# A change to a kernel

A Trainium2 kernel in raw Bass. Each change is traced through the code before it is run; then its result is given, and at the end why.

## The inputs

From the reference program:

~~~python
D_MODEL = 1024
BATCH = 1
SEQ = 512
DEPTH = 2
CHUNK = 64
N_A_LAYERS = DEPTH // 2
N_B_LAYERS = DEPTH - N_A_LAYERS
MIX_WIDTH = D_MODEL
MEM_TOKENS = 256
MEM_HEADS = 4
MEM_WIDTH = D_MODEL // 4
MEM_HEAD_DIM = MEM_WIDTH // MEM_HEADS
A_WIDTH = MIX_WIDTH - MEM_WIDTH
A_HEADS = 4
A_HEAD_DIM = A_WIDTH // A_HEADS
A_CONV = 4
B_HEAD_DIM = 64
B_HEADS = A_WIDTH // B_HEAD_DIM
B_WIDTH = B_HEADS * B_HEAD_DIM
BAND_CHUNKS = 9
BAND = BAND_CHUNKS * CHUNK
KV_PAD = BAND - CHUNK
MAX_REL = 128
REL_SIZE = MAX_REL + CHUNK
D_FF = ((8 * D_MODEL // 3 + 127) // 128) * 128
FFN_CONV = 3
A_IN = 4 * A_WIDTH + 2 * A_HEADS + MEM_WIDTH
B_IN = B_WIDTH + MEM_WIDTH
EPS = 1e-6
DEPTH_2 = 1
QBLOCK = 128
MIX_WIDTH_2 = D_MODEL
DIFF_HEADS = 4
DIFF_DH = 64
DIFF_VD = 2 * DIFF_DH
FOX_HEADS = 8
FOX_DH = 64
ROPE_THETA = 500000.0
ROPE_DIM = DIFF_DH // 4
D_FF_2 = ((8 * D_MODEL // 3 + 255) // 256) * 256
EPS_2 = 1e-5
NEG = -1e30
DIFF_QK_W = DIFF_HEADS * 2 * DIFF_DH
def setup_inputs(seed=0):
    out = dict(first_inputs(seed))
    for name, value in second_inputs(seed + 1).items():
        if name != "x":
            out[name + "_2"] = value
    return out
def setup_inputs(seed=0):
    import zlib
    import numpy as np
    out = dict(_drawn_inputs(seed))
    spreads = {}
    factors = {'a_conv_b': 5.89,
     'ffn_conv_b': 3.694,
     'norm1_g_2': 3.664,
     'lam_q1_2': 198.712,
     'lam_k1_2': 3.925,
     'lam_q2_2': 24.067,
     'subln_g_2': 14.808,
     'norm2_g_2': 4.481,
     'normf_g_2': 23.194,
     'lam_k2_2': 5.022}
    for name, (base, spread) in spreads.items():
        noise = np.random.default_rng([zlib.crc32(name.encode()), seed]).standard_normal(out[name].shape)
        drawn = base * np.exp(spread * noise) if base else spread * noise
        out[name] = __import__('jax').numpy.asarray(drawn.astype(out[name].dtype))
    for name, factor in factors.items():
        out[name] = (out[name] * factor).astype(out[name].dtype)
    return out
~~~

## The kernel

This version passes the check below. Parts that the changes do not touch are left out, as marked.

~~~python
from contextlib import ExitStack
from functools import partial
import numpy as np
import concourse.bass as bass
from concourse import mybir
F32 = mybir.dt.float32
F32R = mybir.dt.float32r
BF16 = mybir.dt.bfloat16
ALU = mybir.AluOpType
ACT = mybir.ActivationFunctionType
AX = mybir.AxisListType
NEG = -1e30
# ... lines 13 to 23 left out
def ffn_plan(up, upo, gate, gateo, down, idx):
    out = []
    for j0, j1, ks in ((0, 6, ((0, 4), (4, 4), (8, 4))), (6, 11, ((12, 4), (16, 3), (19, 3)))):
        for j in range(j0, j1):
            out.append((gate, idx, 0, 8, gateo + 256 * j, 256))
            out.append((up, idx, 0, 8, upo + 256 * j, 256))
        for mg in range(2):
            for k0, nk in ks:
                out.append((down, idx, k0, nk, 512 * mg, 512))
    return out
def plan():
# ... lines 35 to 37 left out
    u += [("a_w_out", 0, 0, 8, 256 * j, 256) for j in range(4)]
    u += ffn_plan("ffn_w_up", 0, "ffn_w_up", DFF, "ffn_w_down", 0)
    u += [("w_kv", None, 0, 8, 256 * j, 256) for j in range(6)]
    u += [("mem_w_kv", 1, 0, 8, 0, 256), ("mem_w_kv", 1, 0, 8, 256, 256)]
# ... lines 42 to 50 stand in the diff
UNITS = plan()
WOFF = [0]
for _u in UNITS:
    WOFF.append(WOFF[-1] + _u[3] * _u[5])
def columns():
    at, out = 0, {}
    for name, n in [("mix0", 8), ("mix1", 8), ("ffn0", 8), ("ffn1", 8), ("kv", 8), ("final", 8),
                    ("n1", 8), ("n2", 8), ("nf", 8), ("cw", 48), ("cb", 12), ("hg", 6),
# ... lines 59 to 66 left out
def score_order(lay):
    seq = [(x, v[0]) for v in lay for x in (0, 1)]
    at = {t: (L, bi, off) for t, L, bi, off in lay}
    out = []
    for x, t in seq:
        L, bi, off = at[t]
        out.append([x, t, L, (x, bi), off, (x, bi) not in [o[3] for o in out], False])
# ... lines 74 to 76 left out
def pairs_soft(stage):
    ps = []
    def some(kind, n, lay, sink, first):
        for m in range(n):
            ps.append({"kind": kind, "m": m, "lay": lay, "jlay": JF if lay is FULL256 else JL,
                       "sink": (sink, first + m), "p": len(ps), "order": score_order(lay),
# ... lines 83 to 100 left out
OUT_ORDER = {"A": ([6, 7, 0, 1, 2, 3, 5, 4], 5), "B": ([6, 7, 0, 1, 2, 3, 4, 5], 6),
# ... lines 102 to 104 left out
def order():
    steps, done = [], set()
    deferred, waiting, norms, timed = [], [], [], []
    now = {"conv": 0, "unit": 0, "tile": None}
    def put(*x):
        steps.append(x)
    def conv_ahead(end):
        while now["conv"] < min(end, len(UNITS)) and (now["conv"] < NCV or now["conv"] - NCV in done):
            for x in (0, 1):
                put("conv", now["conv"], x)
            now["conv"] += 1
    def take(ahead=2):
        n = now["unit"]
        now["unit"] += 1
        conv_ahead(n + ahead)
        return n
    def run_deferred():
        while deferred:
            put(*deferred.pop(0))
    def sink(*x):
        put(*x)
        if x[0] == "conv_in":
            deferred.append(("silu", x[1], x[2]))
        if x[0] == "gate":
            timed.extend([[1, ("gates_later",)], [2, ("gates_rest",)], [5, ("gate_columns",)], [6, ("m_rows",)]])
        if x[0] == "fg":
            timed.extend([[0, ("fg_later",)], [1, ("fg_rest",)], [3, ("rows",)]])
        if x[0] == "rope":
            deferred.append(("rope_later", x[1], x[2]))
    def tile_done(*x):
        waiting.append(x)
        run_deferred()
        for t in list(timed):
            t[0] -= 1
            if t[0] < 0:
                timed.remove(t)
                put(*t[1])
        if norms:
# ... lines 143 to 148 stand in the diff
    def flush_norms():
        while norms:
            step = norms.pop(0)
            if step:
                put(*step)
    def g_fm(nunits, acts, name, what, N=512, m0=0):
        m = m0
        for _ in range(nunits):
            n = take()
            for c in range(0, UNITS[n][5], 128):
                put("fm", name, m, n, c, acts, N, what)
                now["tile"] = ("lin", name, m)
                if c + 128 >= UNITS[n][5]:
                    done.add(n)
# ... lines 163 to 165 left out
    def g_tm(nunits, acts, name, what, ntt=4, u0=0):
        for un in range(u0, u0 + nunits):
            n = take()
            for t0 in range(0, ntt, 2):
                put("tm", name, t0, un, n, acts, what)
                now["tile"] = ("lin", name, t0, un)
                if t0 + 2 >= ntt:
                    done.add(n)
                tile_done(what, name, t0, un)
                yield
    def fm(*a, **k):
        for _ in g_fm(*a, **k):
            pass
    def tm(*a, **k):
        for _ in g_tm(*a, **k):
            pass
    def fill(gens, n):
        while gens and n > 0:
            try:
                next(gens[0])
                n -= 1
            except StopIteration:
                gens.pop(0)
    def rstd(i, eps):
        norms.extend([None, ("rstd_first", i, eps), ("rstd_second", i)])
    def mem_kv(name, between=None):
        fm(1, "mem" + name, "mk" + name, "mkcp", N=256)
        if between:
# ... lines 194 to 200 stand in the diff
            if before:
                before(p)
            early = p >= 2 and us[p - 2]["kind"] == "diff"
            if p < n:
                put("scores", stage, p)
            if early:
                put("values", stage, p - 2)
                put("od", stage, us[p - 2]["sink"][1], p - 2)
            if p < n:
                for x in (0, 1):
# ... lines 211 to 223 stand in the diff
                put("turn", stage, p - 1, 0)
            fill(gens, second)
            if between:
                between(p)
            if 1 <= p <= n:
                put("turn", stage, p - 1, 1)
            if p < n:
                for x in (0, 1):
                    put("norm_p", stage, p, x)
    opened = []
    def out_first(stage):
        for u in range(2):
            n = take(2 if u == 0 else 1)
            for c in (0, 128):
                put("out_first", stage, 2 * u + c // 128, n, c)
                opened.append((n, c))
                yield
    def out_rest(stage, nrm):
        m = 0
        while opened:
            n, c = opened.pop(0)
            put("out_rest", stage, m, n, c)
            if c:
                done.add(n)
                conv_ahead(n + 3)
            tile_done("res_norm", stage, m, nrm)
            m += 1
        for u in range(2, 4):
            n = take()
            for c in (0, 128):
                put("out_all", stage, m, n, c)
                if c:
                    done.add(n)
                tile_done("res_norm", stage, m, nrm)
                m += 1
    def ffn(i, acts, end):
        put("fence", f"ffn{i}")
        for half, (j0, j1, ks) in enumerate(HALVES):
# ... lines 262 to 267 left out
            for mg in range(2):
                k0 = 0
                for gi, nk in enumerate(ks):
                    n = take()
                    for mi in range(4):
                        put("down", i, half, mg, gi, mi, n, k0, nk)
                        if gi == 2:
                            put("res_ffn", i, half, 4 * mg + mi, hread if half else None)
                    done.add(n)
# ... lines 277 to 283 left out
    now["conv"] = 1
    take()
    put("mk_first", 0)
    done.add(0)
# ... lines 288 to 292 left out
    conv_ahead(4)
# ... lines 294 to 296 left out
    fm(1, "mix0", "gate", "gate")
    fm(1, "mix0", "qmA", "R")
    def qk(j):
        return [g_fm(1, "mix0", "q", "conv_in", m0=2 * j), g_fm(1, "mix0", "k", "conv_in", m0=2 * j)]
    put("lam")
    def vA(j):
        return [g_tm(1, "mix0", "vA", "v", u0=j)]
    gens = qk(0) + vA(0) + qk(1) + vA(1) + qk(2) + vA(2) + [g_fm(3, "mix0", "o", "o")]
    fill(gens, 1)
# ... lines 306 to 313 stand in the diff
            put("m_row", "E", 0)
    soft("A", gens, lambda p: ((1, 2), (2, 1), (1, 2), (1, 0))[p], rows_out)
    put("m_prep", 0)
# ... lines 317 to 320 left out
    put("m_scores", 0)
    put("m_prep", 2)
    fill(gens, 2)
# ... lines 324 to 330 stand in the diff
    put("m_norm", 0)
    put("m_norm", 1)
    for hd in (2, 3):
        put("m_row", "E", hd)
    fill(gens, 1)
    put("m_scores", 2)
# ... lines 337 to 348 stand in the diff
    fill(gens, 99)
    early = [out_first("A")]
    fill(early, 1)
    for t in (3, 5, 4):
        put("gated", t)
    fill(early, 3)
# ... lines 355 to 359 left out
    fm(3, "kv", "kB", "R")
# ... lines 361 to 363 left out
    rd = now["tile"]
    conv_ahead(now["unit"] + 2)
# ... lines 366 to 371 left out
    fm(1, "mix1", "qmB", "R")
    gens = [g_fm(3, "mix1", "qB", "R"), out_first("B")]
    put("fence", "band")
    for h in range(4):
        put("bias", h)
    def next_bias(p):
        if 2 <= p < 6:
            put("bias", 2 * p)
            put("bias", 2 * p + 1)
    soft("B", gens, lambda p: {6: (0, 0), 7: (0, 1), 8: (1, 1), 9: (1, 0)}.get(p, (1, 0)), None, next_bias)
    out_rest("B", "ffn1")
    rstd("ffn1", 60)
# ... lines 384 to 395 stand in the diff
            put("x_final", 4 * j + 2 * i)
            put("x_final", 4 * j + 2 * i + 1)
    run_deferred()
    gens = []
    for j in range(2):
        gens += [g_fm(1, "n1", "fq", "R", m0=2 * j), g_fm(1, "n1", "fk", "R", m0=2 * j),
                 g_tm(1, "n1", "fv", "v", u0=j)]
    put("fence", "fox")
# ... lines 404 to 412 stand in the diff
    def between_C(p):
        places.append(p)
        here = places.count(p) - 1
        for step in after_values.get((p, here), []):
            put(*step)
        if 3 <= p < 7 and here == 0:
# ... lines 419 to 425 stand in the diff
    put("sums_first")
    put("keep", 3)
    put("rstd_first", "last", 61)
# ... lines 429 to 431 left out
    return steps
# ... lines 433 to 436 left out
    def mark(self, engine, kind, *name):
        self.n[kind] = self.n.get(kind, 0) + 1
        self.value[(kind,) + name] = self.n[kind]
        self.latest[engine] = (kind, self.n[kind])
        return self.sems.get(kind), 1
    def at(self, kind, *name):
        if not self.sems:
            return None, 0
        return self.sems[kind], self.value[(kind,) + name]
# ... lines 446 to 455 left out
    def wait_ge(self, sem, value):
        if sem is not None and self.passed.get(sem.name, 0) < value:
            self.passed[sem.name] = value
            self.e.wait_ge(sem, value)
class Dry:
    def _(self, *a, **k):
# ... lines 462 to 464 left out
    affine_select = dma_start = then_inc = wait_ge = _
def program(nc, wall, xt, memt, colsd, biasd, consts, rope, out):
    ctx = ExitStack()
    with ctx:
# ... lines 469 to 471 left out
        at = ev.at
# ... lines 473 to 493 left out
        sq = [place(f"sq{i}", [128, 512]) for i in range(2)]
# ... lines 495 to 524 left out
        acc2 = gg = None
        for i in range(3):
            top[0] = base
            if i == 1:
                acc2 = place("acc2", [128, 512])
# ... lines 530 to 550 left out
        bias = [place(f"bias{i}", [128, 512]) for i in range(4)]
        space["B"] = soft_space("B", 1280)
        top[0] = base_C
        dq, dmL = both("dq", [128, 4, 512], "dqr")
# ... lines 555 to 583 left out
        s_bias = [sem(f"bias{i}") for i in range(4)]
        s_first = [sem(f"first{i}") for i in range(3)] + [s_raw[0]]
# ... lines 586 to 645 left out
        def soft_drain(stage, u, key):
# ... lines 647 to 655 left out
        drains = {"mkcp": "mkv", "mvcp": "mkv", "gate": "gate", "R": "linR", "conv_in": "cvin", "o": "linR",
                  "v": "vev", "g": "fg", "u": "fz", "fg": "fgG", "rope": "ropeU"}
# ... lines 658 to 660 left out
        od_diag = [diag, acc]
        def tensor(e):
            w, mark = Lane(e), partial(ev.mark, "pe")
            turns, drained = list(range(8)), [None] * 8
            def bank(name, drain, hold=False):
                b = turns.pop(0)
                if not hold:
                    turns.append(b)
# ... lines 669 to 682 left out
            def sums(b, src, col0, key):
# ... lines 684 to 686 left out
                mm.then_inc(*mark(*key))
            def spread(what, b, before, key, d=diag):
                w.wait_ge(*at("diag", what, 3))
# ... lines 690 to 697 stand in the diff
                    for m in mixed_at(stage, k):
                        w.wait_ge(*at(*m))
                    H, L = mixed(stage, k)
                    for i, (ww, x) in enumerate(((W[0], H), (W[0], L), (W[1], H))):
                        mm = e.matmul(ps[b][:, :], ww[:, k, c:c + 128], x, start=(k == seq[0] and i == 0),
                                      stop=(k == seq[-1] and i == 2))
                mm.then_inc(*mark(*key))
            for what, *a in STEPS:
                if what == "start":
                    b, _ = bank("start", None)
# ... lines 708 to 730 left out
                elif what == "keep":
                    b, _ = bank("keep", None)
# ... lines 733 to 779 left out
                elif what == "rstd_first":
                    if a[0] == "last":
                        b = BANK[("rs", "last")]
                        w.wait_ge(*at("sqA", "last", 7))
                        for i in range(4):
                            mm = e.matmul(ps[b][:, i:i + 1], sq[1][:, i * 128:i * 128 + 128], ones[:, 0:1],
# ... lines 786 to 804 left out
                elif what == "join_first":
# ... lines 806 to 808 left out
                    w.wait_ge(*at("accP", "n1", 7))
                    sums(b, acc, 0, ("sums", "n1"))
                    w.wait_ge(*at("acc2", 7))
                    sums(b, acc2, 4, ("sums", "join"))
# ... lines 813 to 818 stand in the diff
                    b, before = bank("gf", ("gateD", "z"))
                    if before:
                        w.wait_ge(*at(*before))
# ... lines 822 to 832 left out
                elif what == "scores":
# ... lines 834 to 837 left out
                    for x, t, L, key, c, opens, last in u["order"]:
                        if opens:
                            bs[key] = bank(("s", stage, p) + key, soft_drain(stage, u, key))
                    for m in soft_qk_at(u):
                        w.wait_ge(*at(*m))
                    for x, t, L, key, c, opens, last in u["order"]:
                        b, before = bs[key]
# ... lines 845 to 849 left out
                        if last and not masked:
                            mm.then_inc(*mark("scores", stage, p, *key))
                    if masked:
                        for x, t, L, key, c, opens, last in u["order"]:
                            mm = e.matmul(ps[bs[key][0]][:, c + L - 128:c + L], identb, mcaus, start=False, stop=last)
                            if last:
                                mm.then_inc(*mark("scores", stage, p, *key))
                elif what == "turn":
                    stage, p, x = a
                    u = SOFT[stage][p]
                    P, _ = soft_P(u, x)
# ... lines 861 to 893 left out
                elif what == "m_scores":
# ... lines 895 to 899 left out
                    for n in (0, 1):
                        for hd, (j, L, bi, off) in ([(hd, v) for hd in (h0, h0 + 1) for v in JL] if n == 0 else
# ... lines 902 to 905 left out
                            t, r, _ = pieces(hd)[n]
# ... lines 907 to 913 left out
                elif what == "m_values":
                    hd = a[0]
                    P = Pm[hd % 3]
# ... lines 917 to 929 left out
                elif what == "m_sums":
# ... lines 931 to 939 left out
                elif what in ("out_first", "out_rest", "out_all"):
                    stage, m, n, c = a
                    seq, early = OUT_ORDER[stage]
# ... lines 943 to 946 left out
                    if what == "out_first":
                        out_part(stage, b, n, c, seq[:early], ("outa", stage, m))
                    elif what == "out_rest":
                        b = BANK[("out", stage, m)]
# ... lines 951 to 957 stand in the diff
                    i, half, mg, gi, mi, n, k0, nk = a
                    m = 4 * mg + mi
                    W = [x[n % NCV][:, 0:nk * 512].rearrange("p (k c) -> p k c", k=nk) for x in (WH, WL)]
                    if gi == 0:
                        if mi == 0:
                            held = [bank(("down", i, half, 4 * mg + x), ("xf", i, half, 4 * mg + x))
# ... lines 964 to 966 left out
                    b = BANK[("down", i, half, m)]
                    for kx in range(nk):
                        k = k0 + kx
                        w.wait_ge(*at(*weights_at(n, kx)))
                        w.wait_ge(*at("fH", i, half, k))
                        w.wait_ge(*at("fL", i, half, k))
# ... lines 973 to 976 left out
                    mm.then_inc(*mark("down", i, half, mg, gi, mi))
                    FREED[n] = ("down", i, half, mg, gi, mi)
# ... lines 979 to 1012 left out
        def scalar(e):
            w, mark = Lane(e), partial(ev.mark, "act")
            for what, *a in STEPS:
# ... lines 1016 to 1043 left out
                elif what == "mem_part":
                    mr, mH, _, landed = mem_layer[a[0]]
# ... lines 1046 to 1057 left out
                elif what == "square":
# ... lines 1059 to 1061 left out
                    elif mul == "act":
                        if k >= 4:
                            w.wait_ge(*at("accD", "mix0", k - 2))
                        e.activation(sq[k % 2][:, :], X[:, k, :], ACT.Square).then_inc(*mark("sqA", "mix0", k))
# ... lines 1066 to 1091 left out
                elif what == "gates_later":
# ... lines 1093 to 1095 left out
                    e.activation(gt, gt, ACT.Ln, bias=1.0).then_inc(*mark("gateA", "ln"))
# ... lines 1097 to 1135 left out
                elif what == "silu":
                    name, m = a
                    dst, _ = conv_dst[name]
# ... lines 1139 to 1205 left out
                elif what == "m_values":
                    hd = a[0]
                    for n, (t, r, _) in enumerate(pieces(hd)):
# ... lines 1209 to 1220 stand in the diff
                elif what == "gated":
                    t = a[0]
                    w.wait_ge(*at("mgate", t))
                    e.activation(mixH_A[:, t, :], q[:, t, :], ACT.Copy).then_inc(*mark("mxH", t))
                elif what == "res_norm":
# ... lines 1226 to 1231 left out
                    else:
                        for x in SQ_USED.get((st, m), [("accP", st, m - 2)] if m > 2 else []):
                            w.wait_ge(*at(*x))
                        e.activation(sq[m % 2][:, :], X[:, m, :], ACT.Square).then_inc(*mark("sqA", st, m))
                elif what == "g":
# ... lines 1237 to 1244 left out
                    else:
                        e.activation(y[:, :], gq[:, :], ACT.Identity, bias=col(f"fb{i}", m),
# ... lines 1247 to 1249 left out
                elif what == "u":
                    name, m = a
                    i = int(name[1])
                    half = m >= 12
                    k = m - 12 * half
# ... lines 1255 to 1259 left out
                elif what == "res_ffn":
                    i, half, m, hread = a
# ... lines 1262 to 1269 left out
                    if i == 1:
                        w.wait_ge(*at("gg"))
                        w.wait_ge(*at(*hread))
                        e.activation(hH[:, m, :], X[:, m, :], ACT.Copy, scale=gg[:, m:m + 1]).then_inc(
                            *mark("hH", "n1", m))
                        if m == 0:
                            e.activation(acc2[:, :], X[:, 0, :], ACT.Square, scale=col("final")).then_inc(
                                *mark("sqB", 0))
                        else:
                            if m >= 2:
                                w.wait_ge(*at("accP", st, m - 1))
                            e.activation(sq[(m + 1) % 2][:, :], X[:, m, :], ACT.Square,
                                         scale=col("final", m)).then_inc(*mark("sqB", m))
# ... lines 1283 to 1285 left out
                    else:
                        if i == 1 and m >= 2:
                            w.wait_ge(*at("acc2", m - 1))
                        elif m > 2:
                            w.wait_ge(*at("accD" if i == 2 else "accP", st, m - 2))
                        e.activation(sq[m % 2][:, :], X[:, m, :], ACT.Square).then_inc(*mark("sqA", st, m))
# ... lines 1292 to 1294 left out
                elif what == "join_first":
                    w.wait_ge(*at("sums", "join"))
                    e.activation(small[:, 0:4], ps[BANK[("rs", "join")]][:, 0:4], ACT.Sqrt, bias=small[:, 60:61],
                                 scale=1.0 / 1024).then_inc(*mark("rsq", "n1"))
                    w.wait_ge(*at("jsq", 1))
                    e.activation(small[:, 44:48], small[:, 40:44], ACT.Sqrt, bias=small[:, 61:62]).then_inc(
                        *mark("rsq", "join"))
                elif what == "join_second":
                    w.wait_ge(*at("spread", "n1"))
# ... lines 1304 to 1309 stand in the diff
                    h = a[0]
                    if h >= 4:
                        w.wait_ge(*at("sxb", "B", h // 2, h % 2, 1))
                    e.dma_start(bias[h % 4][:, :], biasd[:, h * 512:h * 512 + 512]).then_inc(s_bias[h % 4], 16)
                elif what == "rope_load":
                    e.dma_start(RC[:, :], rope[:, 0:512]).then_inc(s_RC, 16)
                    e.dma_start(RS[:, :], rope[:, 512:1024]).then_inc(s_RS, 16)
                elif what == "fg_later":
# ... lines 1318 to 1321 left out
                    e.activation(t, t, ACT.Ln, bias=1.0).then_inc(*mark("fgA", "ln"))
# ... lines 1323 to 1334 left out
                elif what == "od":
                    _, hd, i = a
                    w.wait_ge(*at("pv", "C", i))
                    e.activation(dq[:, hd, :], ps[BANK[("v", "C", i)]][:, :], ACT.Copy, scale=2.0 ** -40).then_inc(
# ... lines 1339 to 1342 left out
                elif what == "od_spread":
                    hd = a[0]
                    w.wait_ge(*at("odD", hd, "y"))
                    e.activation(dmH[:, hd, :], dq[:, hd, :], ACT.Copy).then_inc(*mark("odH", hd))
        def vector(e):
            w, mark = Lane(e), partial(ev.mark, "dve")
            def diagonal(what, c, key, n=4, d=diag):
                w.wait_ge(*at(*key))
# ... lines 1351 to 1359 left out
                                              op1=ALU.mult)
            def low_part(st, k, g):
                w.wait_ge(*at("hH", st, k))
# ... lines 1363 to 1368 stand in the diff
                elif what == "fence":
                    ev.join("dve", a[0])
                    for eng in ("pe", "act", "pool"):
# ... lines 1372 to 1380 left out
                elif what == "mem_part":
                    mr, mH, mL, _ = mem_layer[a[0]]
# ... lines 1383 to 1388 left out
                elif what == "scaled":
                    st, k, _ = a
# ... lines 1391 to 1395 left out
                elif what == "square":
                    st, k, adder, mul = a
                    if k >= 1:
                        w.wait_ge(*at("sqA" if mul == "act" else "sqP", "mix0", k))
                        w.wait_ge(*(at("accD", "mix0", k - 1) if k > 1 else at("sqA", "mix0", 0)))
                        e.tensor_tensor(acc[:, :], acc[:, :], sq[k % 2][:, :], ALU.add).then_inc(
# ... lines 1402 to 1409 left out
                elif what == "join_first":
                    p = ps[BANK[("rs", "join")]]
                    w.wait_ge(*at("rsq", "n1"))
# ... lines 1413 to 1422 left out
                    for x in RCOL_USED["n1"]:
                        w.wait_ge(*at(*x))
                    e.tensor_tensor(small[:, 4:8], small[:, 36:40], small[:, 32:36], ALU.mult).then_inc(
# ... lines 1426 to 1431 stand in the diff
                    w.wait_ge(*at("lin", name, m))
                    w.wait_ge(*at("Rsb", "mix0"))
                    times_R(O[0:8, 0, :], ps[BANK[(name, m)]][0:8, :], rows=slice(0, 8)).then_inc(
                        *mark("gate", name, m))
                elif what == "gates_later":
                    w.wait_ge(*at("gates", "f"))
                    e.tensor_scalar(gz, ps[BANK["gf"]][0:4, :], col("gf", p=slice(0, 4)), None, ALU.add).then_inc(
# ... lines 1439 to 1442 left out
                elif what == "gates_rest":
# ... lines 1444 to 1446 left out
                    e.tensor_tensor(gt, gt, gz, ALU.add).then_inc(*mark("gateD", "sp"))
                    e.memset(ga, 1.0).then_inc(*mark("gateD", "one"))
                    w.wait_ge(*at("gateD", "one"))
                    e.tensor_tensor_scan(gz, ga, gt, 0.0, ALU.mult, ALU.add).then_inc(*mark("gateD", "cum"))
                    w.wait_ge(*at("gateD", "cum"))
                    e.tensor_scalar(gt, O[0:4, 0, :], col("gi", p=slice(0, 4)), None, ALU.add).then_inc(
                        *mark("gateD", "i"))
                    w.wait_ge(*at("gateD", "i"))
                    e.tensor_tensor(gt, gt, gz, ALU.add).then_inc(*mark("gateD", "a"))
# ... lines 1456 to 1476 left out
                elif what == "conv_in":
# ... lines 1478 to 1485 left out
                    for d in (1, 2, 3):
                        if d > 1:
                            w.wait_ge(*at("cvD", name, m, d - 1))
                        e.scalar_tensor_tensor(out=dst[:, m, d:512], in0=s[:, 0:512 - d],
                                               scalar=col("cw", 12 * (3 - d) + c0 + m), in1=dst[:, m, d:512],
                                               op0=ALU.mult, op1=ALU.add).then_inc(*mark("cvD", name, m, d))
# ... lines 1492 to 1518 left out
                elif what == "norm_p":
# ... lines 1520 to 1522 left out
                    second = u["kind"] == "diff" and x == 1
# ... lines 1524 to 1533 left out
                    for t, L, bi, off in u["lay"]:
                        o = bi * 512 + off
                        if second:
                            e.scalar_tensor_tensor(out=P[:, o:o + L], in0=P[:, o:o + L], scalar=st[:, 12 + t:13 + t],
                                                   in1=soft_P(u, 0)[0][:, o:o + L], op0=ALU.mult,
                                                   op1=ALU.add).then_inc(*mark("nrD", stage, p, x, t))
# ... lines 1540 to 1568 left out
                elif what == "m_scores":
                    for hd in (a[0], a[0] + 1):
                        P = Pm[hd % 3]
# ... lines 1572 to 1578 left out
                elif what == "m_values":
                    hd = a[0]
                    t, r, _ = pieces(hd)[1]
# ... lines 1582 to 1616 left out
                elif what == "res_norm":
                    stage, m, st = a
                    w.wait_ge(*at("out", stage, m))
                    e.tensor_tensor(X[:, m, :], X[:, m, :], ps[BANK[("out", stage, m)]][:, :], ALU.add).then_inc(
                        *mark("xo", stage, m))
                    low_part(st, m, col(st, m))
                elif what == "g":
# ... lines 1624 to 1631 left out
                    if i < 2:
                        w.wait_ge(*at("fcvA", i, m))
                        for d, c in ((1, 22 + m), (2, m)):
                            if d == 2:
                                w.wait_ge(*at("fcvD", i, m, 1))
                            e.scalar_tensor_tensor(out=y[:, d:512], in0=gq[:, 0:512 - d], scalar=col(f"fw{i}", c),
                                                   in1=y[:, d:512], op0=ALU.mult, op1=ALU.add).then_inc(
# ... lines 1639 to 1647 left out
                                    ALU.mult).then_inc(*mark("fz", name, m))
                elif what == "res_ffn":
                    i, half, m, _ = a
                    st = FFN_NEXT[i]
# ... lines 1652 to 1664 stand in the diff
                        e.tensor_tensor(acc[:, :], acc[:, :], sq[m % 2][:, :], ALU.add).then_inc(
                            *mark("accD", st, m))
                elif what == "gg":
                    e.tensor_tensor(gg[:, :], col("final", 0, 8), col("n1", 0, 8), ALU.mult).then_inc(*mark("gg"))
# ... lines 1669 to 1673 left out
                elif what == "lam_later":
# ... lines 1675 to 1678 left out
                    e.tensor_scalar(small[:, 12:13], small[:, 12:13], -0.2, None, ALU.add).then_inc(
                        *mark("lamD", "neg"))
                elif what == "fg":
                    name, m = a
                    w.wait_ge(*at("lin", name, m))
                    w.wait_ge(*at("Rsb", "n1"))
                    times_R(Gf[96:128, :], ps[BANK[(name, m)]][96:128, :], rows=slice(96, 128)).then_inc(
                        *mark("fgG", name, m))
                elif what == "fg_later":
                    z, t = g3[0][:, :], g3[1][:, :]
                    w.wait_ge(*at("fgates"))
                    e.tensor_scalar(z, ps[BANK["fgf"]][0:8, :], col("bf", p=slice(0, 8)), None, ALU.add).then_inc(
# ... lines 1691 to 1694 left out
                elif what == "fg_rest":
# ... lines 1696 to 1699 left out
                    e.tensor_tensor(t, t, z, ALU.add).then_inc(*mark("fgD", "sp"))
                    e.memset(one, 1.0).then_inc(*mark("fgD", "one"))
                    w.wait_ge(*at("fgD", "one"))
                    e.tensor_tensor_scan(ncum[:, :], one, t, 0.0, ALU.mult, ALU.add).then_inc(*mark("fgD", "n"))
                elif what == "rope":
                    name, m = a
                    w.wait_ge(*at("lin", name, m))
                    w.wait_ge(*at("Rsb", "n1"))
                    for x in ROPE_BEFORE[(name, m)]:
                        w.wait_ge(*at(*x))
                    times_R(U1[m % 2][:, :], ps[BANK[(name, m)]][:, :], 0.125 if name == "dq" else 1.0).then_inc(
                        *mark("ropeU", name, m))
                elif what == "rope_later":
# ... lines 1713 to 1718 left out
                    e.tensor_tensor(U2[m % 2][:, :], ps[BANK[("rope", name, m)]][:, :], RS[:, :], ALU.mult).then_inc(
# ... lines 1720 to 1722 left out
                    e.tensor_tensor(dst[:, m, :], dst[:, m, :], U2[m % 2][:, :], ALU.add).then_inc(
                        *mark("rope", name, m))
                elif what == "x_final":
                    k = a[0]
                    w.wait_ge(*at("Rsb", "join"))
                    w.wait_ge(*at("hL", "n1", k))
                    w.wait_ge(*at("sqB", k))
                    w.wait_ge(*at("sqA", "n1", k))
# ... lines 1731 to 1737 left out
                elif what == "od_two":
                    hd = a[0]
                    w.wait_ge(*at("odsum", hd))
                    e.tensor_scalar(small[:, 16 + 4 * hd:20 + 4 * hd], ps[BANK[("odn", hd)]][:, 0:4], 1.0 / 128,
                                    1e-5 * 2.0 ** -80, ALU.mult, ALU.add).then_inc(*mark("odD", hd, "m"))
# ... lines 1743 to 1759 left out
                elif what == "store":
                    for h, k, n in STORES:
# ... lines 1762 to 1764 left out
                        R = ps[BANK[("R", "last", h)]][:, 0:256].rearrange("p (o t) -> p o t", o=1)
                        e.tensor_tensor(o, o, R.broadcast_to([128, n, 256]), ALU.mult).then_inc(*mark("yD", h, k))
        def gpsimd(e):
            w, mark = Lane(e), partial(ev.mark, "pool")
            for what, *a in STEPS:
# ... lines 1770 to 1782 left out
                elif what == "mem_part":
                    mr, mH, mL, _ = mem_layer[a[0]]
# ... lines 1785 to 1790 left out
                elif what == "square":
                    st, k, adder, mul = a
                    if mul == "pool":
# ... lines 1794 to 1796 left out
                        e.tensor_tensor(sq[k % 2][:, :], X[:, k, :], X[:, k, :], ALU.mult).then_inc(
# ... lines 1798 to 1802 left out
                elif what == "m_scores":
                    for hd in (a[0], a[0] + 1):
                        P = Pm[hd % 3]
# ... lines 1806 to 1811 left out
                elif what == "m_values":
                    hd = a[0]
                    t, r, _ = pieces(hd)[0]
# ... lines 1815 to 1824 left out
                elif what == "res_norm":
                    stage, m, st = a
                    if m:
                        w.wait_ge(*at("sqA", st, m))
                        w.wait_ge(*(at("accP", st, m - 1) if m > 1 else at("sqA", st, 0)))
                        e.tensor_tensor(acc[:, :], acc[:, :], sq[m % 2][:, :], ALU.add).then_inc(
# ... lines 1831 to 1838 left out
                elif what == "u":
                    name, m = a
                    i = int(name[1])
                    half = m >= 12
                    k = m - 12 * half
                    w.wait_ge(*at("fH", i, int(half), k))
                    e.tensor_tensor(F[i]["L"][:, k, :], F[i]["Z"][m % 2][:, :], F[i]["H"][:, k, :].bitcast(F32),
                                    ALU.subtract).then_inc(*mark("fL", i, int(half), k))
                elif what == "res_ffn":
                    i, half, m, _ = a
                    st = FFN_NEXT[i]
                    if half and i < 2 and m:
                        w.wait_ge(*at("sqA", st, m))
                        w.wait_ge(*(at("accP", st, m - 1) if m > 1 else at("sqA", st, 0)))
                        e.tensor_tensor(acc[:, :], acc[:, :], sq[m % 2][:, :], ALU.add).then_inc(
                            *mark("accP", st, m))
                elif what == "bias":
                    h = a[0]
                    w.wait_ge(s_bias[h % 4] if ev.sems else None, 16 * (h // 4 + 1))
                    e.memset(bias[h % 4][0:64, 448:512], NEG).then_inc(*mark("biasN", h))
# ... lines 1859 to 1865 left out
                elif what == "od_low":
# ... lines 1867 to 1870 left out
                    e.tensor_tensor(sq[hd % 2][:, :], dq[:, hd, :], dq[:, hd, :], ALU.mult).then_inc(
                        *mark("odsq", hd))
                elif what == "od_spread":
                    hd = a[0]
                    w.wait_ge(*at("odH", hd))
                    e.tensor_tensor(dmL[:, hd, :], dq[:, hd, :], dmH[:, hd, :].bitcast(F32), ALU.subtract).then_inc(
# ... lines 1877 to 1930 left out
        for i, (x, _) in enumerate(DIAG_SEQ):
# ... lines 1932 to 1948 left out
        def _(e):
            sync(e)
        @block.scalar
        def _(e):
            scalar(e)
        @block.vector
        def _(e):
            vector(e)
        @block.gpsimd
        def _(e):
            gpsimd(e)
        @block.tensor
        def _(e):
# ... lines 1962 to 1977 left out
    C, S = np.ones((128, 512), np.float32), np.zeros((128, 512), np.float32)
# ... lines 1979 to 1982 left out
def kernel(**inputs):
# ... lines 1984 to 2010 left out
    bias = np.ascontiguousarray(z["b_rel_bias"][0][:, idx].transpose(1, 0, 2).reshape(128, 12 * 512))
    consts, rope = shape_constants()
# ... lines 2013 to 2019 left out
    args = [nc.dram_tensor("in_" + n, a.shape, F32, kind="ExternalInput").ap() for n, a in arrays.items()]
    args.append(nc.dram_tensor("out_y", (128, 4096), F32, kind="ExternalOutput").ap())
# ... lines 2022 to 2025 left out
~~~

## The check

Each version is built for the chip and then run in the instruction-level simulator with its race detector on. The run must end, and the outputs must be finite and agree with the reference within bounds. A version can fail by a data race, a semaphore race, a deadlock, NaN or inf, wrong values, a read of memory that it has not written, or a refusal by the build. The simulator fills memory that was never written with NaN and refuses most reads of bytes that still belong to an earlier tile.

## Change 1, to the kernel above

~~~diff
--- before.py
+++ after.py
@@ -42,9 +42,8 @@
     u += [("b_w_in", 0, 0, 8, 256 * j, 256) for j in (3, 0, 1, 2)]
     u += [("b_w_out", 0, 0, 8, 256 * j, 256) for j in range(4)]
     u += ffn_plan("ffn_w_up", 0, "ffn_w_up", DFF, "ffn_w_down", 1)
-    u += [("w_in_2", 0, 0, 8, 256 * j, 256) for j in (0, 1)]
-    u += [("w_in_2", 0, 0, 8, 2952, 128)]
-    u += [("w_in_2", 0, 0, 8, 256 * j, 256) for j in (2, 3, 4, 5, 6, 8, 10, 7, 9, 11)]
+    u += [("w_in_2", 0, 0, 8, 0, 256), ("w_in_2", 0, 0, 8, 2952, 128)]
+    u += [("w_in_2", 0, 0, 8, 256 * j, 256) for j in (1, 2, 3, 4, 5, 6, 8, 10, 7, 9, 11)]
     u += [("w_out_2", 0, 0, 8, 256 * j, 256) for j in range(4)]
     u += ffn_plan("w_up_2", 0, "w_gate_2", 0, "w_down_2", 0)
     return u
@@ -143,6 +142,8 @@
             step = norms.pop(0)
             if step:
                 put(*step)
+                if step[0] == "join_second":
+                    deferred.append(("join_third",))
         if not norms:
             while waiting:
                 sink(*waiting.pop(0))
@@ -194,7 +195,7 @@
             conv_ahead(now["unit"] + 2)
             between()
         tm(1, "mem" + name, "mv" + name, "mvcp", ntt=2)
-    def soft(stage, gens, per, before=None, after=None, between=None):
+    def soft(stage, gens, per, before=None, between=None):
         us = SOFT[stage]
         n = len(us)
         for p in range(n + 2):
@@ -211,13 +212,14 @@
                     put("probs", stage, p, x)
             if early:
                 put("od_low", us[p - 2]["sink"][1])
-            if after:
-                after(p)
+            first, second = per(p)
+            if p >= n:
+                fill(gens, first)
             if p >= 2 and not early:
                 put("values", stage, p - 2)
                 put(us[p - 2]["sink"][0], stage, us[p - 2]["sink"][1], p - 2)
-            first, second = per(p)
-            fill(gens, first)
+            if p < n:
+                fill(gens, first)
             if between:
                 between(p)
             if 1 <= p <= n and 0 in us[p - 1]["turned"]:
@@ -306,8 +308,7 @@
     put("lam_later")
     fill(gens, 1)
     def rows_out(p):
-        if p:
-            conv_ahead(now["unit"] + 2)
+        conv_ahead(now["unit"] + 2)
         if p == 3:
             for hd in (0, 1):
                 put("m_row", "M", hd)
@@ -324,7 +325,10 @@
     put("m_values", 0)
     put("m_values", 1)
     put("m_prep", 3)
-    fill(gens, 2)
+    fill(gens, 1)
+    put("m_den", 0)
+    put("m_den", 1)
+    fill(gens, 1)
     put("m_sums", 0)
     put("m_sums", 1)
     fill(gens, 1)
@@ -337,12 +341,14 @@
     fill(gens, 2)
     put("m_values", 2)
     put("m_values", 3)
-    fill(gens, 2)
+    fill(gens, 1)
+    put("m_den", 2)
+    put("m_den", 3)
+    fill(gens, 1)
     put("m_sums", 2)
     put("m_sums", 3)
     for t in range(3):
         put("gated", t)
-    fill(gens, 1)
     put("m_norm", 2)
     put("m_norm", 3)
     run_deferred()
@@ -384,12 +390,13 @@
     put("fence", "acc2")
     put("gg")
     ffn(1, "ffn1", None)
-    norms.extend([("join_first",), ("join_second",)])
+    norms.extend([None, ("join_first",), ("join_second",)])
     put("fence", "C")
     put("rope_load")
     put("chunk_bias")
-    fm(2, "n1", "dq", "rope")
+    fm(1, "n1", "dq", "rope")
     fm(1, "n1", "fgate", "fg")
+    fm(1, "n1", "dq", "rope", m0=2)
     fm(2, "n1", "dk", "rope")
     for j in range(2):
         for i, _ in enumerate(g_tm(1, "n1", "dv", "v", u0=j)):
@@ -404,9 +411,9 @@
     gens.append(out_first("C"))
     after_values = {(2, 1): [("od_two", 0)], (3, 1): [("od_two", 1)], (4, 1): [("od_two", 2)],
                     (5, 1): [("od_two", 3)], (6, 0): [("od_all",)], (6, 1): [("od_diag", 0), ("od_diag", 1)],
-                    (7, 0): [("od_spread", 0), ("od_spread", 1), ("od_diag", 2), ("od_diag", 3)]}
+                    (7, 1): [("od_spread", 0), ("od_spread", 1), ("od_diag", 2), ("od_diag", 3)]}
     places = []
-    def after_C(p):
+    def last_spreads(p):
         if p == 8:
             put("od_spread", 2)
             put("od_spread", 3)
@@ -419,7 +426,7 @@
             put("cum", 2 * (p - 3))
             put("cum", 2 * (p - 3) + 1)
     soft("C", gens, lambda p: {4: (1, 0), 5: (1, 0), 6: (1, 0), 7: (1, 0), 8: (1, 1), 9: (1, 1)}.get(p, (1, 1)),
-         None, after_C, between_C)
+         last_spreads, between_C)
     out_rest("C", "n2")
     rstd("n2", 61)
     ffn(2, "n2", None)
@@ -690,8 +697,8 @@
                 if before:
                     w.wait_ge(*at(*before))
                 e.matmul(ps[b][:, :], ones, d[:, :], start=True, stop=True).then_inc(*mark(*key))
-            def out_part(stage, b, n, c, ks, key):
-                seq, _ = OUT_ORDER[stage]
+            def out_part(stage, b, n, c, ks, key, alone=False):
+                seq = ks if alone else OUT_ORDER[stage][0]
                 W = [x[n % NCV][:, :].rearrange("p (k c) -> p k c", k=8) for x in (WH, WL)]
                 for k in ks:
                     w.wait_ge(*at(*weights_at(n, k)))
@@ -813,6 +820,7 @@
                 elif what == "join_second":
                     b, before = bank(("R", "n1"), ("Rsb", "n1"))
                     spread("n1", b, before, ("spread", "n1"))
+                elif what == "join_third":
                     b, before = bank(("R", "join"), ("Rsb", "join"))
                     spread("join", b, before, ("spread", "join"))
                 elif what == "gates_later":
@@ -951,7 +959,7 @@
                         out_part(stage, b, n, c, seq[early:], ("out", stage, m))
                         turns.append(b)
                     else:
-                        out_part(stage, b, n, c, seq, ("out", stage, m))
+                        out_part(stage, b, n, c, list(range(8)), ("out", stage, m), True)
                     if what != "out_first":
                         FREED[n] = ("out", stage, m)
                 elif what == "down":
@@ -1209,12 +1217,14 @@
                         w.wait_ge(*at("mvalues", hd, n))
                         e.activation(q[r, t, :], ps[BANK[("mv", hd, n)]][r, :], ACT.Copy).then_inc(
                             *mark("mnum", hd, n))
-                elif what == "m_sums":
+                elif what == "m_den":
                     hd = a[0]
                     r = slice(64, 128) if hd % 2 == 0 else slice(0, 64)
                     w.wait_ge(*at("mden", hd, 1))
                     e.activation(den[hd % 2][r, :], den[hd % 2][r, :], ACT.Square, scale=3e-6 ** 0.5).then_inc(
                         *mark("mden2", hd))
+                elif what == "m_sums":
+                    hd = a[0]
                     w.wait_ge(*at("mfac", hd, 0))
                     e.activation(fac[hd % 2][:, :], fac[hd % 2][:, :], ACT.Sqrt, scale=1.0 / 192).then_inc(
                         *mark("mfacA", hd))
@@ -1304,6 +1314,7 @@
                     for x in R_USED["n1"]:
                         w.wait_ge(*at(*x))
                     e.activation(Rsb[:, :], ps[BANK[("R", "n1")]][:, :], ACT.Copy).then_inc(*mark("Rsb", "n1"))
+                elif what == "join_third":
                     w.wait_ge(*at("spread", "join"))
                     e.activation(acc2[:, :], ps[BANK[("R", "join")]][:, :], ACT.Copy).then_inc(*mark("Rsb", "join"))
                 elif what == "bias":
@@ -1363,6 +1374,10 @@
                 e.scalar_tensor_tensor(out=hL[:, k, :], in0=X[:, k, :], scalar=g,
                                        in1=hH[:, k, :].bitcast(F32), op0=ALU.mult,
                                        op1=ALU.subtract).then_inc(*mark("hL", st, k))
+            def add_square(m):
+                w.wait_ge(*at("sqB", m))
+                w.wait_ge(*(at("acc2", m - 1) if m > 1 else at("sqB", 0)))
+                e.tensor_tensor(acc2[:, :], acc2[:, :], sq[(m + 1) % 2][:, :], ALU.add).then_inc(*mark("acc2", m))
             for what, *a in STEPS:
                 if what == "start":
                     pass
@@ -1426,6 +1441,7 @@
                         *mark("rcol", "n1"))
                 elif what == "join_second":
                     diagonal("n1", small[:, 4:8], ("rcol", "n1"))
+                elif what == "join_third":
                     diagonal("join", small[:, 32:36], ("rcol", "n1"))
                 elif what == "gate":
                     name, m = a
@@ -1652,13 +1668,12 @@
                     w.wait_ge(*at("down", i, half, m // 4, 2, m % 4))
                     e.tensor_tensor(X[:, m, :], X[:, m, :], ps[BANK[("down", i, half, m)]][:, :], ALU.add).then_inc(
                         *mark("xf", i, half, m))
+                    if half and i == 1 and m > 1:
+                        add_square(m - 1)
                     if half and i < 2:
                         low_part(st, m, col("kv", m) if i == 0 else gg[:, m:m + 1])
-                    if half and i == 1 and m:
-                        w.wait_ge(*at("sqB", m))
-                        w.wait_ge(*(at("acc2", m - 1) if m > 1 else at("sqB", 0)))
-                        e.tensor_tensor(acc2[:, :], acc2[:, :], sq[(m + 1) % 2][:, :], ALU.add).then_inc(
-                            *mark("acc2", m))
+                    if half and i == 1 and m == 7:
+                        add_square(7)
                     if half and i == 2 and 0 < m < 7:
                         w.wait_ge(*at("sqA", st, m))
                         w.wait_ge(*(at("accD", st, m - 1) if m > 1 else at("sqA", st, 0)))
~~~

### Trace

1. Hunks in order.
- `plan`: `w_in_2` units become 0, 2952 (128 wide), 1, 2, and so on.
- `tile_done`: after `join_second` it appends `("join_third",)` to `deferred`.
- `soft`: `after` is dropped; for `p >= n` the first fill moves ahead of `values`.
- `rows_out`: `conv_ahead` also runs at p=0.
- New `m_den` steps; a fill before `m_norm` 2 goes.
- Norm list gains `None`; `fgate` goes between dq 0/1 and dq 2/3.
- Stage C: the (7,0) steps move to (7,1); `od_spread` 2 and 3 go to `before`.
- `out_part`: `alone`, with k order 0..7 for `out_all`.
- PE, ACT and DVE bodies of `join_second` are split, with banks ("R","n1") and ("R","join"), `diag`, `acc2`.
- ACT `m_sums` is split. DVE `add_square` works on `acc2`, `sq`, semaphores `sqB` and `acc2`.

2. Do weight units still match consumers? `fm(1,"n1","dq")` takes columns 0..255, tiles 0 and 1. `fm(1,"n1","fgate")` takes the 128-wide unit, one tile. `fm(1,...,m0=2)` takes j=1 with `m = m0`, tiles 2 and 3. Then dk takes j=2,3. They match; `WOFF` is recomputed from `_u[3] * _u[5]`.

3. Norm queue by hand, [None, join_first, join_second]. Tile dq0: None pops. Tile dq1: `join_first`. Tile fgate: `join_second`, `join_third` enters `deferred`, then rope dq0, rope dq1 and fg sink, each rope adding a `rope_later`. Tile dq2: `run_deferred` emits `join_third`, rope_later dq0, rope_later dq1; then `fg_later` times out and rope dq2 sinks. At most two ropes precede their `rope_later`, so `U1[m % 2]` takes slots 0 and 1 once each. The dq2 rope writes `U1[0]` after rope_later dq0 in step order, with the waits of `ROPE_BEFORE` (its construction is left out).

4. Could `join_third` be lost? `flush_norms` does not append it. The list is empty after the third tile, many tiles before anything later, so `tile_done` handles it. `x_final` waits `at("Rsb","join")`, and its step stands later in the dv loop.

5. Is the split race-free on `diag`? DVE writes it for n1, PE reads it after `at("diag", what, 3)`, and DVE writes again for join. The order n1, join is unchanged; the wait of `diagonal` for the previous spread is in left-out lines, but the sequence it follows is the same. Its source `small[:, 32:36]` is not written by any printed rope or fg line. `acc2` is overwritten by ACT after `at("spread","join")`, whose chain includes `sums` of `acc2`; ACT had also waited `("sums","join")` in `join_first`.

6. Can banks make a cycle there? New allocations run dq0, dq1, rs, fg, R n1, dq2, R join, rope dq0, rope dq1. The ninth reuses the bank of dq0, drained by `ropeU` dq0. That DVE step waits `lin` dq0 and `Rsb` n1, and the latter comes from ACT `join_second`, ahead in every stream. All waits point to earlier steps or, within one step, to work that does not wait back for them (in `join_second` and `join_third` DVE to PE to ACT), so no loop forms.

7. `add_square`. DVE at m=0 and 1 adds nothing; m=2 adds 1; m=7 adds 6, then low_part 7, then adds 7. Marks are 1..7 in order. At m=1 the second wait is `at("sqB",0)`, the writer of `acc2`; afterwards it is `acc2` m-1, so each same-engine read-after-write has a semaphore.

8. Is `sq` overwritten too soon? ACT writes sqB(m) to `sq[(m+1)%2]` and sqA(m+1) to the same slot. sqA(m) waits `at("acc2", m - 1)` for m>=2; m=1 has nothing pending because sqB(0) went to `acc2`. sqB(m) waits accP m-1. The slots are protected.

9. Does the delay deadlock? Middle trip m=4: ACT sqA(4) waits acc2(3), done by DVE in its step 4 just after xf 4. DVE there waits sqB(3), which needs accP(2), which needs sqA(2). Each goes back. Last: add_square(7) waits sqB(7), which waits accP(6), then sqA(6), then acc2(5), made at DVE m=6. It terminates.

10. `m_den`. ACT waits `at("mden", hd, 1)`. Both `m_values` steps of those heads precede it; the line that marks mden is left out. Other engines have no `m_den` branch and ignore it. The square still precedes the ACT `Sqrt` on `fac`, and both former waits remain. The removed fill is made up by `fill(gens, 99)`.

11. `alone`: seq is 0..7, so start is at k=0, i=0 and stop at k=7, i=2. The first matmul clears the bank bits as the Trainium skill's PSUM page requires, and each k still waits its weights and `mixed_at`. `out_rest` keeps the old seq, so its start stays in `out_first`.

12. Earlier fill, stage B. Units 0 and 1 appear to be memory (sinks 6, 7), since bias 4 waits `sxb` of pair 2; six heads-pairs follow. qB has six tiles, used at p=0..5. `out_first` comes at p=7 (second), 8 (both), 9 (first). Its first six k are 6,7,0,1,2,3, the last from unit 5, whose values stand at p=7 before the second fill. At p=8 nothing from unit 6 is needed. Satisfied.

13. Stage C. Tiles: 2·(2+2+2)=12. Fills: 8 over p=0..3, 4 over p=4..7, so the first `out_first` is at p=8, now before `values` 6. od_spread 2 and 3 now come at the start of p=8, ahead of it; od_diag 2,3 come at (7,1), after od_spread 0,1 have released `diag` and `acc`. Fox values 4 and 5 stand at p=6 and 7. If the early count of C included unit 6, PE would wait on itself. The C entry of `OUT_ORDER` is left out; nothing printed shows that.

14. Stage A: at p=2 and 3 one extra tile precedes `values`; its drains come with its own step. `conv_ahead` at p=0 is bounded by `now["conv"] - NCV in done`, so no live weight slot is rewritten.

15. Held banks at p=9: four held, four turning. A values bank waits an earlier drain only, hence progress.

16. Weighing: no printed line gives a fault. The riskiest change is C's `out_first` ahead of values 6, for which the `od_spread` move closes the diff part and the hidden early count leaves a deadlock possible. The riskiest new access, `sq` under delayed `acc2` adds, is closed by `w.wait_ge(*at("acc2", m - 1))`. The version is expected to pass.

Verdict before the run: it passes the check (chance of passing: 77 in 100).

### Result

The version failed with a data race.

~~~text
RaceCondition: Single-core race (core 0)
WRITE(bias0_145) without proper synchronization with prior op WRITE(bias0_145) that updates bias0 to 32, but this WRITE only waited on bias0 >= 16. Both are SDMA packets (numbered per (queue, engine) ring, over the whole run, in the order their producers registered them): prior is packets on HWDGE queue of Activation (qActDynamicHW) engines 0,1,2,3,4,5,6,7,8,9,10,11,12,13,14,15 (#22 on engine 0); current is packets on HWDGE queue of Activation (qActDynamicHW) engines 0,1,2,3,4,5,6,7,8,9,10,11,12,13,14,15 (#24 on engine 0): same ring (engine 0), but no packet from #22 up to (not including) #24  [cut]
Prior Instruction I-1315 : ACT DMACopy wait:S[s_sxb]>=20 out=[dt.float32@bias0_145_set:[[512, 128], [1, 512]]] in=[dt.float32@in_bias_set+2048:[[6144, 128], [1, 512]]] queue=qActDynamicHW mode=Copy oob_is_err=True cce_op=AluOpType.bypass single_packet=False ant_dge_precooked=True  update:S[bias0]+=16
Current Instruction I-1320 : ACT DMACopy out=[dt.float32@bias0_145_set:[[512, 128], [1, 512]]] in=[dt.float32@in_bias_set+2048:[[6144, 128], [1, 512]]] queue=qActDynamicHW mode=Copy oob_is_err=True cce_op=AluOpType.bypass single_packet=False ant_dge_precooked=True  update:S[bias0]+=16
~~~

## Trying a fix

Both DMAs of the message write bias0 from `in_bias_set+2048`, which is 4 * 512: both are `bias` 4. The prior waits `s_sxb` >= 20 and raises bias0 to 32. The current one carries no wait, since `Lane.wait_ge` skips a value already passed. The message is cut after its ring remark. The call `soft("B", ..., None, next_bias)` passes `next_bias` fifth. That place was `after`, called once per `p`; with `after=None` dropped it is `between`, called after the first fill and again after the second. So at p=2 `bias` 4 and 5 are put twice, and likewise the pairs up to 10 and 11. A repair has to put each once, here after `probs` of that p, whose `sxb` the load awaits. `between_C` already tells its calls apart through `here`, so only stage B needs a guard.

~~~diff
--- before.py
+++ after.py
@@ -381,6 +381,8 @@
     for h in range(4):
         put("bias", h)
+    loaded = []
     def next_bias(p):
-        if 2 <= p < 6:
+        if 2 <= p < 6 and p not in loaded:
+            loaded.append(p)
             put("bias", 2 * p)
             put("bias", 2 * p + 1)
~~~

Each of `bias` 4 to 11 is now put once, at the first `between`, so the count 16 * (h // 4 + 1) is true again and each load follows its `sxb` wait. The step stands after that p's first fill and values instead of before them, but still two pairs ahead of its reader, and awaits only earlier steps. The remaining risk is a second fault behind this one, above all stage C's `out_first` ahead of `values` or the delayed adds. Chance of passing: 85 in 100.

The patched version passed the check.

The run confirms the double call: with `p not in loaded` each of `bias` 4 to 11 is put once, so the patch cures the fault. It gives up no part of the change and adds no wait. The patched version was not run on a chip. That `sxb` is marked in `probs`, and that the reader is two pairs later, rests on left-out lines. No other printed callback needs the guard: `between_C` has `here`.

## Why change 1 failed

The Trainium skill's DMA page says that, even on one queue of one DMA engine, a later descriptor's completion does not show that an earlier one has finished writing, and that a wait for the full completion count is what orders two writes. The second load of `bias` 4 waited for neither that count nor anything that follows it. Before the change, `after` ran once per p, so each reuse of a bias slot came with a fresh `sxb` wait.

A chip would be exposed too. The two DMAs carry equal bytes, but the late one can overwrite Pool's `NEG` memset. Its extra 16 also takes bias0 to 48, the value Pool awaits for h = 8, before that load lands. No run shows either effect.

The trace in hindsight. Step 1 noted "`after` is dropped", and no later step asked which callers passed it by position. Step 12 went through stage B's fills and cited `sxb`, but took the bias steps as issued once.

Counting the five positional arguments of the stage B call, then hand-running p = 2, gives bias 4, 5, 4, 5. The Pool line `16 * (h // 4 + 1)` shows that one load per h was assumed.

Step 16's "no printed line gives a fault" is therefore false. Its remaining worry, a deadlock from stage C's early `out_first`, was not what the message reports, and the patched version keeps that order and passes.

To carry over. When a change removes or moves a parameter of a helper that emits steps, rebind every positional call and count how often each callback now runs. A duplicated DMA step can lose its wait to wait elision and shift every later semaphore count.
